# Two extra weight-slab slots for the first experts: 23-slot ring, SBUF re-layout and smaller DMA scratch

A Trainium2 kernel in raw Bass, reviewed for correctness before it was run.

## The reference

~~~python
import math
import jax, jax.numpy as jnp
from jax import lax
import numpy as np
D_MODEL = 1024
BATCH = 1
SEQ = 256
DEPTH = 2
MEM_LEN = 256
EPS = 1e-6
SB_HEADS = 8
SB_HEAD_DIM = 64
SB_WIDTH = SB_HEADS * SB_HEAD_DIM
SB_BLOCK = 128
GLA_HEADS = 4
GLA_DK = 64
GLA_DV = 128
GLA_KW = GLA_HEADS * GLA_DK
GLA_VW = GLA_HEADS * GLA_DV
GLA_GATE_RANK = 16
GLA_GATE_TAU = 16.0
GLA_CHUNK = 64
CA_HEADS = 4
CA_HEAD_DIM = 128
CA_WIDTH = CA_HEADS * CA_HEAD_DIM
N_BRANCH = 3
IN_SPLITS = (SB_WIDTH, SB_WIDTH, SB_WIDTH, GLA_KW, GLA_KW, GLA_VW, GLA_GATE_RANK, GLA_VW, CA_WIDTH, N_BRANCH * D_MODEL)
IN_WIDTH = 3 * SB_WIDTH + 2 * GLA_KW + 2 * GLA_VW + GLA_GATE_RANK + CA_WIDTH + N_BRANCH * D_MODEL
D_FF = 2816
N_EXPERTS = 8
TOP_K = 2
D_FF_EXPERT = 3584
N_DENSE = (DEPTH + 1) // 2
N_MOE = DEPTH // 2
kernel_name = 'hybrid_sb_gla_memxattn_moe_trunk'
def rms_norm(x, g):
    xf = x.astype(jnp.float32)
    y = xf * lax.rsqrt(jnp.mean(xf * xf, axis=-1, keepdims=True) + EPS)
    return (y * g.astype(jnp.float32)).astype(x.dtype)
def split_heads(t, n):
    b, s, w = t.shape
    return t.reshape(b, s, n, w // n).transpose(0, 2, 1, 3)
def merge_heads(t):
    b, h, s, d = t.shape
    return t.transpose(0, 2, 1, 3).reshape(b, s, h * d)
def stick_breaking_attention(q, k, v):
    s_len, d = q.shape[2], q.shape[3]
    scale = d ** -0.5
    outs = []
    for i in range(s_len // SB_BLOCK):
        q0 = i * SB_BLOCK
        q1 = q0 + SB_BLOCK
        qb = q[:, :, q0:q1].astype(jnp.float32)
        kb = k[:, :, :q1].astype(jnp.float32)
        z = jnp.einsum('bhtd,bhsd->bhts', qb, kb) * scale
        causal = jnp.arange(q1)[None, :] < jnp.arange(q0, q1)[:, None]
        log_beta = jax.nn.log_sigmoid(z)
        log_1m_beta = jnp.where(causal, log_beta - z, 0.0)
        tail = lax.cumsum(log_1m_beta, axis=3, reverse=True) - log_1m_beta
        w = jnp.where(causal, jnp.exp(log_beta + tail), 0.0)
        outs.append(jnp.einsum('bhts,bhsd->bhtd', w.astype(v.dtype), v[:, :, :q1]))
    return jnp.concatenate(outs, axis=2)
def gla_chunked(q, k, v, log_a):
    b_, h_, s_len, dk = q.shape
    dv = v.shape[-1]
    c = GLA_CHUNK
    n = s_len // c
    qf = q.astype(jnp.float32).reshape(b_, h_, n, c, dk) * (dk ** -0.5)
    kf = k.astype(jnp.float32).reshape(b_, h_, n, c, dk)
    vf = v.astype(jnp.float32).reshape(b_, h_, n, c, dv)
    cum = jnp.cumsum(log_a.astype(jnp.float32).reshape(b_, h_, n, c, dk), axis=3)
    cum_last = cum[:, :, :, -1:, :]
    q_dec = qf * jnp.exp(cum)
    k_inv = kf * jnp.exp(-cum)
    k_end = kf * jnp.exp(cum_last - cum)
    tri = jnp.tril(jnp.ones((c, c), dtype=bool))
    scores = jnp.where(tri, jnp.einsum('bhnid,bhnjd->bhnij', q_dec, k_inv), 0.0)
    o_intra = jnp.einsum('bhnij,bhnjv->bhniv', scores, vf)
    kv_chunk = jnp.einsum('bhnjd,bhnjv->bhndv', k_end, vf)
    decay_chunk = jnp.exp(cum_last[:, :, :, 0, :])
    def step(state, inp):
        dec, kv = inp
        return dec[..., None] * state + kv, state
    _, states = lax.scan(step, jnp.zeros((b_, h_, dk, dv), jnp.float32),
                         (jnp.moveaxis(decay_chunk, 2, 0), jnp.moveaxis(kv_chunk, 2, 0)))
    states = jnp.moveaxis(states, 0, 2)
    o_inter = jnp.einsum('bhnid,bhndv->bhniv', q_dec, states)
    return (o_intra + o_inter).reshape(b_, h_, s_len, dv).astype(v.dtype)
def memory_cross_attention(q, mk, mv):
    d = q.shape[-1]
    s = jnp.einsum('bhtd,bhmd->bhtm', q.astype(jnp.float32), mk.astype(jnp.float32)) * (d ** -0.5)
    p = jax.nn.softmax(s, axis=-1)
    return jnp.einsum('bhtm,bhmd->bhtd', p.astype(mv.dtype), mv)
def hybrid_mixer(x, mem, norm_g, w_in, sb_q_g, sb_k_g, gla_a_up, gla_a_b, gla_o_g, ca_q_g, ca_k_g,
                 mem_norm_g, w_mem_kv, w_br_sb, w_br_gla, w_br_ca, w_out):
    b_, s_len, dm = x.shape
    h = rms_norm(x, norm_g)
    proj = h @ w_in
    offsets = np.cumsum(IN_SPLITS)[:-1].tolist()
    sb_q, sb_k, sb_v, g_q, g_k, g_v, g_a, g_r, ca_q, gates = jnp.split(proj, offsets, axis=-1)
    q_a = rms_norm(split_heads(sb_q, SB_HEADS), sb_q_g)
    k_a = rms_norm(split_heads(sb_k, SB_HEADS), sb_k_g)
    o_a = merge_heads(stick_breaking_attention(q_a, k_a, split_heads(sb_v, SB_HEADS)))
    log_a = jax.nn.log_sigmoid((g_a @ gla_a_up + gla_a_b).astype(jnp.float32)) / GLA_GATE_TAU
    o_b = gla_chunked(split_heads(g_q, GLA_HEADS), split_heads(g_k, GLA_HEADS),
                      split_heads(g_v, GLA_HEADS), split_heads(log_a, GLA_HEADS))
    o_b = merge_heads(rms_norm(o_b, gla_o_g)) * jax.nn.silu(g_r)
    mkv = rms_norm(mem, mem_norm_g) @ w_mem_kv
    m_k, m_v = jnp.split(mkv, 2, axis=-1)
    q_c = rms_norm(split_heads(ca_q, CA_HEADS), ca_q_g)
    k_c = rms_norm(split_heads(m_k, CA_HEADS), ca_k_g)
    o_c = merge_heads(memory_cross_attention(q_c, k_c, split_heads(m_v, CA_HEADS)))
    g = jax.nn.sigmoid(gates.astype(jnp.float32)).astype(x.dtype).reshape(b_, s_len, N_BRANCH, dm)
    merged = g[:, :, 0] * (o_a @ w_br_sb) + g[:, :, 1] * (o_b @ w_br_gla) + g[:, :, 2] * (o_c @ w_br_ca)
    return merged @ w_out
def swiglu(h, w_gate_up, w_down):
    gt, up = jnp.split(h @ w_gate_up, 2, axis=-1)
    return (jax.nn.silu(gt) * up) @ w_down
def moe_swiglu(h, w_router, w_gate_up, w_down):
    b_, s_len, dm = h.shape
    t = h.reshape(-1, dm)
    logits = (t @ w_router).astype(jnp.float32)
    top_val, top_idx = lax.top_k(logits, TOP_K)
    top_w = jax.nn.softmax(top_val, axis=-1)
    combine = jnp.sum(jax.nn.one_hot(top_idx, N_EXPERTS, dtype=jnp.float32) * top_w[..., None], axis=1)
    combine = combine.astype(t.dtype)
    y = jnp.zeros_like(t)
    for e in range(N_EXPERTS):
        y = y + combine[:, e:e + 1] * swiglu(t, w_gate_up[e], w_down[e])
    return y.reshape(b_, s_len, dm)
def setup_inputs(seed: int = 0) -> dict:
    key = jax.random.key(seed)
    ks = jax.random.split(key, 24)
    f32 = jnp.float32
    L = DEPTH
    def nrm(k, shape, fan_in):
        return jax.random.normal(k, shape, f32) * (fan_in ** -0.5)
    def gain(k, shape):
        return 1.0 + 0.1 * jax.random.normal(k, shape, f32)
    return {
        'x': jax.random.normal(ks[0], (BATCH, SEQ, D_MODEL), f32),
        'mem': jax.random.normal(ks[1], (BATCH, MEM_LEN, D_MODEL), f32),
        'mix_norm_g': gain(ks[2], (L, D_MODEL)),
        'w_in': nrm(ks[3], (L, D_MODEL, IN_WIDTH), D_MODEL),
        'sb_q_g': gain(ks[4], (L, SB_HEAD_DIM)),
        'sb_k_g': gain(ks[5], (L, SB_HEAD_DIM)),
        'gla_a_up': nrm(ks[6], (L, GLA_GATE_RANK, GLA_KW), GLA_GATE_RANK),
        'gla_a_b': 0.1 * jax.random.normal(ks[7], (L, GLA_KW), f32),
        'gla_o_g': gain(ks[8], (L, GLA_DV)),
        'ca_q_g': gain(ks[9], (L, CA_HEAD_DIM)),
        'ca_k_g': gain(ks[10], (L, CA_HEAD_DIM)),
        'mem_norm_g': gain(ks[11], (L, D_MODEL)),
        'w_mem_kv': nrm(ks[12], (L, D_MODEL, 2 * CA_WIDTH), D_MODEL),
        'w_br_sb': nrm(ks[13], (L, SB_WIDTH, D_MODEL), SB_WIDTH),
        'w_br_gla': nrm(ks[14], (L, GLA_VW, D_MODEL), GLA_VW),
        'w_br_ca': nrm(ks[15], (L, CA_WIDTH, D_MODEL), CA_WIDTH),
        'w_out': nrm(ks[16], (L, D_MODEL, D_MODEL), D_MODEL),
        'ffn_norm_g': gain(ks[17], (L, D_MODEL)),
        'ff_w_gate_up': nrm(ks[18], (N_DENSE, D_MODEL, 2 * D_FF), D_MODEL),
        'ff_w_down': nrm(ks[19], (N_DENSE, D_FF, D_MODEL), D_FF),
        'moe_w_router': nrm(ks[20], (N_MOE, D_MODEL, N_EXPERTS), D_MODEL),
        'moe_w_gate_up': nrm(ks[21], (N_MOE, N_EXPERTS, D_MODEL, 2 * D_FF_EXPERT), D_MODEL),
        'moe_w_down': nrm(ks[22], (N_MOE, N_EXPERTS, D_FF_EXPERT, D_MODEL), D_FF_EXPERT),
    }
def reference(x, mem, mix_norm_g, w_in, sb_q_g, sb_k_g, gla_a_up, gla_a_b, gla_o_g, ca_q_g, ca_k_g,
              mem_norm_g, w_mem_kv, w_br_sb, w_br_gla, w_br_ca, w_out, ffn_norm_g,
              ff_w_gate_up, ff_w_down, moe_w_router, moe_w_gate_up, moe_w_down):
    for layer in range(DEPTH):
        x = x + hybrid_mixer(x, mem, mix_norm_g[layer], w_in[layer], sb_q_g[layer], sb_k_g[layer],
                             gla_a_up[layer], gla_a_b[layer], gla_o_g[layer], ca_q_g[layer], ca_k_g[layer],
                             mem_norm_g[layer], w_mem_kv[layer], w_br_sb[layer], w_br_gla[layer],
                             w_br_ca[layer], w_out[layer])
        h = rms_norm(x, ffn_norm_g[layer])
        j = layer // 2
        if layer % 2 == 0:
            x = x + swiglu(h, ff_w_gate_up[j], ff_w_down[j])
        else:
            x = x + moe_swiglu(h, moe_w_router[j], moe_w_gate_up[j], moe_w_down[j])
    return x
_drawn_inputs = setup_inputs
def setup_inputs(seed=0):
    import zlib
    import numpy as np
    out = dict(_drawn_inputs(seed))
    spreads = {}
    factors = {'ca_q_g': 2.844}
    for name, (base, spread) in spreads.items():
        noise = np.random.default_rng([zlib.crc32(name.encode()), seed]).standard_normal(out[name].shape)
        drawn = base * np.exp(spread * noise) if base else spread * noise
        out[name] = __import__('jax').numpy.asarray(drawn.astype(out[name].dtype))
    for name, factor in factors.items():
        out[name] = (out[name] * factor).astype(out[name].dtype)
    return out
~~~

## The kernel before

This version passed the check below.

Parts that the change does not touch are left out, as marked.

~~~python
from contextlib import ExitStack
import concourse.bass as bass
from concourse import mybir
F32 = mybir.dt.float32
F32R = mybir.dt.float32r
I32 = mybir.dt.int32
U32 = mybir.dt.uint32
ALU = mybir.AluOpType
ACT = mybir.ActivationFunctionType
AX = mybir.AxisListType
P = 128
SEQ, DM, MEM = 256, 1024, 256
NT = SEQ // P
KT = DM // P
LAYERS = 2
EPS = 1e-6
BW = 512
SB_HEADS, SB_DH = 8, 64
GLA_HEADS, GLA_DK, GLA_DV, GLA_CHUNK, GATE_RANK, GATE_TAU = 4, 64, 128, 64, 16, 16.0
CA_HEADS, CA_DH = 4, 128
BRANCHES = 3
D_FF, EXPERTS, D_EXP = 2816, 8, 3584
C_SBQ, C_SBK, C_SBV, C_GQK, C_GV = 0, BW, 2 * BW, 3 * BW, 4 * BW
C_GA = C_GV + GLA_HEADS * GLA_DV
C_GR = C_GA + GATE_RANK
C_CAQ = C_GR + GLA_HEADS * GLA_DV
C_GATE = C_CAQ + CA_HEADS * CA_DH
SLAB = 1024
RAW, SPLIT = 5, 5
AHEAD = SPLIT - 1
CA_DELAY = 4
GROUP = 4
EXP_SLAB = 2048
EXP_RAW, LOAD = 21, 3
SINGLE_SLOTS = 2
FF_BLOCKS = [(c, min(BW, D_FF - c)) for c in range(0, D_FF, BW)]
FF_PARTS = [FF_BLOCKS[:3], FF_BLOCKS[3:]]
FF_KT = 3 * BW // P
STEP = [(c, min(DM, D_EXP - c)) for c in range(0, D_EXP, DM)]
STEPS = len(STEP)
GU = [KT * 2 * w // EXP_SLAB for _, w in STEP]
DN = [w // P * DM // EXP_SLAB for _, w in STEP]
EXP_SLABS = sum(GU) + sum(DN)
SINGLE = SINGLE_SLOTS * EXP_SLABS
HT = DM // P
LANE, LANES = 32, 4
OUT = DM // LANES
HT_END = STEP[-1][1] // P
assert EXP_SLABS % EXP_RAW == 0 and EXP_RAW % LOAD == 0
def blocks_of(i):
    return BLOCKS_AT[i] if type(i) is int and i < len(BLOCKS_AT) else FEW_BLOCKS
def column(n):
    return slice(n, n + 1) if type(n) is int else bass.ds(n, 1)
def is_first(i):
    return type(i) is int and i == 0
WIDE_BLOCKS, FEW_BLOCKS = 3, 2
CAP, FEW = WIDE_BLOCKS * LANE, FEW_BLOCKS * LANE
BLOCKS_AT = (3, 2, 3, 2, 3, 3, 2)
FEW_SLOTS = EXPERTS - BLOCKS_AT.count(WIDE_BLOCKS)
RANK_OF_SLOT = (0, 1, 5, 2, 6, 7, 3, 4)
OVER = 6
SLOTS = EXPERTS + OVER
TURNS = 4
BIAS = 32
GAINS = 16 * LAYERS * 10
# ... lines 66 to 80 left out
def product_table(w_in, w_mem_kv, w_br, w_out, ff_gu, ff_down):
# ... lines 82 to 92 left out
    def cols(name, layer, w, c, width, lhs, taker, pair=None):
        if pair is None:
            pair = turn[0] % 2
            turn[0] += 1
# ... lines 97 to 127 left out
def trunk(nc, x_in, mem_in, mix_norm_g, w_in, sb_q_g, sb_k_g, gla_a_up, gla_a_b, gla_o_g, ca_q_g,
          ca_k_g, mem_norm_g, w_mem_kv, w_br_sb, w_br_gla, w_br_ca, w_out, ffn_norm_g, ff_gate_up,
          ff_down, moe_router, moe_slabs, out):
    table = product_table(w_in, w_mem_kv, (w_br_sb, w_br_gla, w_br_ca), w_out, ff_gate_up[0],
                          ff_down[0])
    flat = [s for p in table for s in p.slabs]
    PRE = len(flat)
    tokens = x_in[0].rearrange("(t p) d -> p t d", p=P)
    memory_in = mem_in[0].rearrange("(t p) d -> p t d", p=P)
    result = out[0].rearrange("(t p) d -> p t d", p=P)
    with ExitStack() as ctx:
        def sb(name, shape, dt=F32):
            return ctx.enter_context(nc.sbuf_tensor(name, shape, dt))
        def sem(name):
            return ctx.enter_context(nc.semaphore(name))
        xs = sb("xs", [P, NT, DM])
        head_gains = sb("head_gains", [P, LAYERS, 5])
        gaT = sb("gaT", [BIAS + 1, SEQ])
        ms = sb("ms", [P, 8])
        rstd = sb("rstd", [P, 8])
        hms, hrs = sb("hms", [P, 16]), sb("hrs", [P, 16])
        half = sb("half", [P, 16])
        nms, nrstd = sb("nms", [P, NT]), sb("nrstd", [P, NT])
        mem_rstd = sb("mem_rstd", [P, NT])
        ident = sb("ident", [P, P])
        neg_tri = sb("neg_tri", [P, P])
        neg_one = sb("neg_one", [P, P])
        cum_tri = sb("cum_tri", [P, P])
        rev_tri = sb("rev_tri", [P, P])
        token_no = sb("token_no", [P, NT, 2])
        slot_i = sb("slot_i", [1, 1 + EXPERTS + OVER], I32)
        topu = sb("topu", [P, NT, EXPERTS], U32)
        token_of = sb("token_of", [P, 1], I32)
        route_w = sb("route_w", [P, KT, EXPERTS])
        with ExitStack() as trunk_only:
            def early(name, shape, dt=F32):
                return trunk_only.enter_context(nc.sbuf_tensor(name, shape, dt))
            qT = early("qT", [P, 4, SEQ])
            kT = early("kT", [P, 4, SEQ])
            sv = early("sv", [P, NT, BW])
            gqk = early("gqk", [P, NT, BW])
            tok = early("tok", [P, NT, BW])
            sq = early("sq", [P, NT, BW])
            gv = early("gv", [P, NT, BW])
            gr = early("gr", [P, NT, BW])
            cqT = early("cqT", [P, CA_HEADS, SEQ])
            ckT = early("ckT", [P, CA_HEADS, MEM])
            scr = early("scr", [P, 5120])
            cv = early("cv", [P, NT, BW])
            gates = early("gates", [P, NT, DM])
            w_raw = early("w_raw", [P, RAW, SLAB])
            w_hi = early("w_hi", [P, SPLIT, SLAB], F32R)
            w_lo = early("w_lo", [P, SPLIT, SLAB], F32R)
            gain = early("gain", [P, DM])
            r1 = early("r1", [P, 8192], F32R)
            hn = early("hn", [P, NT, DM])
            xt0 = early("xt0", [P, 2, KT, SEQ], F32R)
            tri = early("tri", [P, 2, P], F32R)
            a_up = early("a_up", [BIAS + 1, LAYERS, GLA_HEADS * GLA_DK])
        exp_raw = sb("exp_raw", [P, EXP_RAW, EXP_SLAB])
        with nc.sbuf_tensor("xg_tok", [P, DM], F32) as xg_tok:
            pass
        yf = sb("yf", [P, DM])
        hs = sb("hs", [P, DM])
        xf = sb("xf", [P, KT, CAP])
        hf = sb("hf", [P, 2, 2 * WIDE_BLOCKS, P])
        sel = sb("sel", [P, NT, P])
        selT = sb("selT", [P, WIDE_BLOCKS, SEQ])
        small = sb("small", [P, 1536])
        exp_slots = [exp_raw[:, n, :] for n in range(EXP_RAW)]
        route_x = exp_raw[:, 19, :].rearrange("p (t k c) -> p t k c", t=NT, k=KT)
        xt1 = r1[:, 0:4096].rearrange("p (s k t) -> p s k t", s=2, k=KT)
        ot = [r1[:, 4096 + 2048 * i:6144 + 2048 * i].rearrange("p (s k t) -> p s k t", s=2, k=4)
              for i in range(2)]
        ht = r1[:, 0:2 * FF_KT * SEQ].rearrange("p (s k t) -> p s k t", s=2, k=FF_KT)
        sb_parts = r1[:, 6144:6144 + 2 * 768].rearrange("p (s h n) -> p s h n", s=2, h=2)
        def view(a, *dims):
            n = 1
            for d in dims:
                n *= d
            v = scr[:, a:a + n]
            names = "abc"[:len(dims)]
# ... lines 210 to 224 left out
        iota_c = rev_tri
        def sm(a, *dims):
            n = 1
            for d in dims:
                n *= d
            v = small[:, a:a + n]
            return v if len(dims) == 1 else v.rearrange("p (a b) -> p a b", b=dims[1])
        E = EXPERTS
        top = sm(16, NT, E)
        picks = small[:, 32:64].rearrange("p (c t e) -> p c t e", c=2, t=NT)
        pick1, pick2 = picks[:, 0], picks[:, 1]
        assign, topi = sm(64, NT, E), sm(80, NT, E)
        w1, w2, wd = sm(104, NT), sm(106, NT), sm(108, NT)
        over, oidx, ozero = sm(112, E), sm(120, E), sm(128, E)
        slotf = sm(144, 1 + SLOTS)
        count, key, rank, cap, few = (sm(240 + 8 * i, E) for i in range(5))
        base = sm(288, OVER)
        pos, comb = sm(296, NT, E), sm(312, NT, E)
        ahead_of = sm(328, E, E)
        slot_pos, slot_comb = sm(400, NT, SLOTS + 1), sm(432, NT, SLOTS + 1)
        before, excess, start_at = sm(464, E), sm(472, E), sm(480, E)
        mk, mtmp = sm(496, SLOTS, E), sm(608, SLOTS, E)
        iota_e, rank_of_slot, order = sm(768, E), sm(776, E), sm(784, OVER)
        pa = ctx.enter_context(nc.psum_tensor("pa", [P, 4 * BW], F32))
        ps = ctx.enter_context(nc.psum_tensor("ps", [P, 4 * BW], F32))
        raw_ready = [sem(f"raw_ready{i}") for i in range(RAW)]
        hi_ready, lo_ready, slab_used = sem("hi_ready"), sem("lo_ready"), sem("slab_used")
        taken = {"act": sem("act_took"), "dve": sem("dve_took"), "rows": sem("tile_took")}
        tile_done, left_done = sem("tile_done"), sem("left_done")
        side_ready, side_free = sem("side_ready"), sem("side_free")
        first_tile = [sem("mem_tile0_loaded"), sem("mem_tile1_loaded")]
        mem_reloaded, first_gain = sem("mem_reloaded"), sem("first_gain")
        x_loaded, gain_loaded, gains_loaded = (sem(n) for n in (
            "x_loaded", "gain_loaded", "gains_loaded"))
        consts = sem("consts")
        norm_sq, norm_ms, norm_rs, norm_done = (sem(f"norm_{n}") for n in ("sq", "ms", "rs", "done"))
        turn_ready, turn_hi, turn_lo = sem("turn_ready"), sem("turn_hi"), sem("turn_lo")
        head_ms, head_rs, head_scaled, head_done = (sem(f"head_{n}") for n in (
            "ms", "rs", "scaled", "done"))
        sb_sp, sb_uu, sb_um, sb_min, sb_exp, sb_wm, sb_hi, sb_tri, sb_u_hi, sb_u_lo = (
            sem(f"sb_{n}") for n in ("softplus", "u", "u_masked", "arg", "weight", "weight_masked",
                                     "hi", "tri", "u_hi", "u_lo"))
        gla_lg, gla_la, gla_exp, gla_dec, gla_sc, gla_zero, gla_mask, gla_state, \
            gla_o, gla_scaled, gla_hi = (sem(f"gla_{n}") for n in (
                "lg", "la", "exp", "dec", "scores", "zero", "masked", "states", "o",
                "scaled", "hi"))
        ca_max, ca_exp, ca_scaled, ca_pt, ca_ptv, ca_hi = (sem(f"ca_{n}") for n in (
            "max", "exp", "scaled", "pT_act", "pT_dve", "hi"))
        branch_lo = sem("branch_lo")
        merge_step = sem("merge_step")
        ff_h, ff_hi, ff_lo = (sem(f"ff_{n}") for n in ("h", "hi", "lo"))
        act_step, dve_step, pool_step = sem("act_step"), sem("dve_step"), sem("pool_step")
        r_const, r_assign, r_gap, r_wd, r_table = (sem(f"route_{n}") for n in (
            "consts", "assigned", "gap", "weights", "table"))
        route_loaded, route_h, route_turned, route_act, route_dve, route_logit, route_pos, \
            route_count = (sem(f"route_{n}") for n in (
                "w_loaded", "h", "turned", "x_act", "x_dve", "logits", "positions", "counts"))
        h_stored = sem("h_stored")
        sel_ready, token_found, token_ready, token_seen, token_loaded = (sem(n) for n in (
            "sel_ready", "token_found", "token_ready", "token_seen", "token_loaded"))
        gathered, x_act, x_dve, selt_turned, selt_ready = (sem(n) for n in (
            "gathered", "x_act", "x_dve", "selt_turned", "selt_ready"))
        e_silu, e_h, e_turned, e_act, e_dve, y_ready, scattered, added = (sem(n) for n in (
            "e_silu", "e_h", "e_turned", "e_act", "e_dve", "y_ready", "scattered", "added"))
        stored, tail_scattered = sem("stored"), sem("tail_scattered")
        first_ready = [sem(f"first_ready{i}") for i in range(EXP_RAW)]
        more_ready = [sem(f"more_ready{i}") for i in range(EXP_RAW // LOAD)]
        end_ready = [sem(f"end_ready{i}") for i in range(LOAD)]
        END = EXP_SLABS - LOAD
        def load_ready(i, j):
            if j % EXP_RAW == END % EXP_RAW:
                return i * 16
            return i * (16 * EXP_SLABS // EXP_RAW) + 16 * (j // EXP_RAW)
        def wait_slab(pe, i, j):
            if type(i) is int and i * EXP_SLABS + j < SINGLE:
                pe.wait_ge(first_ready[j % EXP_RAW], 16 * ((i * EXP_SLABS + j) // EXP_RAW + 1))
            elif j >= END:
                pe.wait_ge(end_ready[j - END], i * 16 + 16)
            elif j % LOAD == 0:
                pe.wait_ge(more_ready[j % EXP_RAW // LOAD], load_ready(i, j))
        def lanes_wide(s):
            return STEP[s][1] // LANES
        def hidden_tiles(s):
            return lanes_wide(s) // P
        def turned_hidden(s):
            dst = ps[:, DM:2 * DM] if s < STEPS - 1 else pa[:, 3 * BW:4 * BW]
            return dst.rearrange("p (m c) -> p m c", c=P)
        def gate_up(s, h, blocks):
            w = lanes_wide(s)
            return pa[:, 0:blocks * BW].rearrange("p (b c) -> p b c", c=BW)[:, :, h * w:(h + 1) * w]
        def hidden_rows(s, blocks):
            w = lanes_wide(s)
            return hs[:, 0:blocks * w].rearrange("p (b c) -> p b c", c=w)
        def dve_number(i, s):
            wide = sum(b == WIDE_BLOCKS for b in BLOCKS_AT[:i])
            return wide * (STEPS - 1) + s + 1
        def lane(a, g):
# ... lines 322 to 328 left out
        h_rows = nc.dram_tensor("h_rows", [SEQ, DM], F32)
# ... lines 330 to 334 left out
        def in_order(side_work, product, alone):
# ... lines 336 to 343 left out
            def finish(name=None):
                while waiting and (name is None or any(n == name for n, _ in waiting)):
                    side()
            alone["start"]()
# ... lines 348 to 370 left out
        NORMED = ("mem_k", "sb_q", "sb_k", "ca_q")
# ... lines 372 to 401 left out
        def after_norm(p):
            return p is first_gate
        def last_out(p):
            return p.name == "out" and p.layer == LAYERS - 1
        def first_out(p):
            return p.name == "out" and p.layer == 0
        LEFT, RIGHT = slice(0, BW), slice(BW, DM)
        LEFT_K, RIGHT_K = slice(0, KT // 2), slice(KT // 2, KT)
# ... lines 410 to 424 left out
            return sum(len(FF_PARTS[i]) for i in range([q for q in table if q.name == "ff_down"]
                                                       .index(p)))
        def hidden_tile(p):
            c = [q for q in table if q.name == "ff_up"].index(p)
            part = [x for x in FF_PARTS if FF_BLOCKS[c] in x][0]
            return (FF_BLOCKS[c][0] - part[0][0]) // P
        @block.sync
        def _(sp):
            sp.dma_start(hn[:, 0, :], memory_in[:, 0, :]).then_inc(first_tile[0], 16)
            sp.dma_start(gain[:, :], mem_norm_g[0].rearrange("(o d) -> o d", o=1)
                         .broadcast_to([P, DM])).then_inc(first_gain, 16)
            sp.dma_start(hn[:, 1, :], memory_in[:, 1, :]).then_inc(first_tile[1], 16)
            EARLY = {20: 1, 16: 1, 15: 1, 13: 1, 12: 1, 10: 1, 4: 1, 3: 1, 2: 1, 1: 2}
            branch1 = [p for p in table if p.name == "branch1"][-1]
            last_gate = [p for p in table if p.name == "gate1"][-1]
            def first_slabs():
                for j in (0, 1, 2, 3, 4, 20, 5, 6, 7, 17, 18, 9, 10, 11, 12, 13, 14, 15, 8, 16, 19):
                    if j == 0:
                        sp.wait_ge(branch_lo, BRANCHES + 1)
                    elif j == 1:
                        sp.wait_ge(branch_lo, BRANCHES + 2)
                    elif j == 4:
                        sp.wait_ge(ca_max, LAYERS)
                    elif j == 20:
                        sp.wait_ge(slab_used, branch1.end)
                    elif j == 5:
                        sp.wait_ge(branch_lo, BRANCHES + 3)
                    elif j == 17:
                        sp.wait_ge(slab_used, last_gate.end)
                    elif j == 9:
                        sp.wait_ge(lo_ready, PRE)
                    elif j == 11:
                        sp.wait_ge(slab_used, PRE)
                    elif j == 8:
                        sp.wait_ge(norm_done, NT * 3 * LAYERS)
                    elif j == 19:
                        sp.wait_ge(route_logit, NT)
                    sp.dma_start(exp_slots[j], moe_slabs[0, j // LOAD, :, j % LOAD, :])\
                        .then_inc(first_ready[j], 16)
                    yield
            def single_slabs(e, i, js):
                for j in js:
                    sp.wait_ge(slab_used, i * EXP_SLABS + (PRE + j + 1 - EXP_RAW))
                    sp.dma_start(exp_slots[j % EXP_RAW], moe_slabs[bass.ds(e, 1), j // LOAD, :, j % LOAD, :]
                                 .rearrange("e p n -> (e p) n"))\
                        .then_inc(first_ready[j % EXP_RAW], 16)
            def expert_slabs(e, i, begin=0):
                for j in range(begin, END, LOAD):
                    sp.wait_ge(slab_used, i * EXP_SLABS + (PRE + j + LOAD - EXP_RAW))
                    n = j % EXP_RAW
                    sp.dma_start(exp_raw[:, n:n + LOAD, :].rearrange("p a n -> p (a n)"),
                                 moe_slabs[bass.ds(e, 1), j // LOAD]
                                 .rearrange("e p a n -> (e p) (a n)"))\
                        .then_inc(more_ready[n // LOAD], 16)
                for j in range(END, EXP_SLABS):
                    sp.wait_ge(slab_used, i * EXP_SLABS + (PRE + j + 1 - EXP_RAW))
                    sp.dma_start(exp_slots[j % EXP_RAW], moe_slabs[bass.ds(e, 1), j // LOAD, :, j % LOAD, :]
                                 .rearrange("e p n -> (e p) n"))\
                        .then_inc(end_ready[j - END], 16)
            first = first_slabs()
            for s, src in enumerate(flat):
# ... lines 486 to 492 left out
                dst = raw_slot(s)[:, 0:sizes[s]]
                if len(src.shape) == 3:
                    dst = dst.rearrange("p (k n) -> p k n", k=src.shape[1])
                sp.dma_start(dst, src).then_inc(raw_ready[s % RAW], 16)
                for _ in range(EARLY.get(PRE - s, 0)):
                    next(first)
            for _ in first:
                pass
            for n in range(EXP_RAW // LOAD):
                sp.sem_inc(more_ready[n], load_ready(SINGLE_SLOTS, n * LOAD) - 16)
            for n in range(LOAD):
                sp.sem_inc(end_ready[n], SINGLE_SLOTS * 16)
            single_slabs(0, 0, range(EXP_RAW, EXP_SLABS))
            sp.wait_ge(r_table, 1)
            slots = sp.value_load(slot_i[0:1, 0:1], min_val=EXPERTS, max_val=SLOTS)
            e = sp.value_load(slot_i[0:1, 2:3], min_val=0, max_val=EXPERTS - 1)
            single_slabs(e, 1, range(EXP_SLABS))
            with sp.Fori(2, slots) as i:
                e = sp.value_load(slot_i[0:1, bass.ds(i + 1, 1)], min_val=0, max_val=EXPERTS - 1)
                expert_slabs(e, i)
            for t in range(NT):
                sp.wait_ge(added, slots * NT + (t + 1))
                sp.dma_start(result[:, t, :], xs[:, t, :]).then_inc(stored, 16)
            sp.wait_ge(stored, NT * 16)
        @block.gpsimd
        def _(pool):
            steps = 0
            def link(ins):
                nonlocal steps
                steps += 1
# ... lines 523 to 538 left out
            def mixer_constants():
                link(pool.memset(a_up[:, :, :], 0.0))
                for l in range(LAYERS):
# ... lines 542 to 547 left out
                    for r in (0, GATE_RANK):
                        pool.dma_start(a_up[r:r + GATE_RANK, l, :], gla_a_up[l])\
                            .then_inc(gains_loaded, 16)
                    pool.dma_start(a_up[BIAS:BIAS + 1, l, :], gla_a_b[l]
                                   .rearrange("(o d) -> o d", o=1)).then_inc(gains_loaded, 16)
                link(pool.memset(gaT[:, :], 0.0))
                link(pool.memset(gaT[BIAS:BIAS + 1, :], 1.0))
                link(pool.memset(neg_tri[:, :], -1.0))
                link(pool.memset(neg_one[:, :], -1.0))
                link(pool.memset(cum_tri[:, :], 1.0 / GATE_TAU))
                link(pool.memset(rev_tri[:, :], 1.0 / GATE_TAU))
                link(pool.affine_select(out=neg_tri[:, :], in_=neg_tri[:, :], compare_op=ALU.is_ge,
                                        fill=0.0, base=0, pattern=[[-1, P]], channel_multiplier=1))
                link(pool.affine_select(out=cum_tri[:, :], in_=cum_tri[:, :], compare_op=ALU.is_ge,
                                        fill=0.0, base=0, pattern=[[1, P]], channel_multiplier=-1))
                link(pool.affine_select(out=rev_tri[:, :], in_=rev_tri[:, :], compare_op=ALU.is_gt,
# ... lines 564 to 697 left out
            def fetch_tokens(i):
                pool.wait_ge(token_ready, i + 1)
                pool.sem_inc(token_seen, 1)
                pool.indirect_dma_start(
                    out=xg_tok[:, :], out_offset=None, in_=h_rows[:, :],
                    in_offset=bass.IndirectOffsetOnAxis(ap=token_of[:, 0:1], axis=0),
                    bounds_check=SEQ - 1, oob_is_err=False).then_inc(token_loaded, 16)
            fetch_tokens(0)
            pool.wait_ge(r_table, 1)
# ... lines 707 to 710 left out
        def _(act):
# ... lines 712 to 717 left out
            def split(s):
                act.wait_ge(raw_ready[s % RAW], 16 * (s // RAW + 1))
                if s >= SPLIT:
                    act.wait_ge(slab_used, s - SPLIT + 1)
                n = sizes[s]
                dst, raw = w_hi[:, s % SPLIT, 0:n], raw_slot(s)[:, 0:n]
# ... lines 724 to 806 left out
            def product(p, side, finish):
# ... lines 808 to 811 left out
                if p.taker != "act":
                    return
                act.wait_ge(slab_used, p.end)
                l = p.layer
                first_memory = l == 0 and p.name in ("mem_k", "mem_v")
# ... lines 817 to 992 left out
            def output(n, blocks):
                act.wait_ge(slab_used, n * EXP_SLABS + PRE)
                act.activation(yf[:, 0:blocks * OUT], ps[:, 0:blocks * OUT], ACT.Copy)\
                    .then_inc(y_ready, 1)
            def expert(i, blocks, blocks_ago, blocks_next):
# ... lines 998 to 1005 left out
                for s in range(STEPS):
                    if s > 0:
                        hidden(s - 1)
                    used += GU[s]
                    act.wait_ge(slab_used, used)
                    act.activation(hidden_rows(s, blocks), gate_up(s, 0, blocks), ACT.Silu)\
                        .then_inc(e_silu, 1)
# ... lines 1013 to 1030 left out
        def _(dve):
# ... lines 1032 to 1154 left out
            def take(p, t):
# ... lines 1156 to 1159 left out
                elif not last_out(p):
                    dve.wait_ge(slab_used, p.end)
                count = NT * (p.nth - 1) + t + 1
                if last_out(p) and t == NT - 1:
# ... lines 1164 to 1168 left out
                    route_scale(0, 1)
                    dve.wait_ge(slab_used, p.end)
                    dve.tensor_tensor(xs[:, t, RIGHT], pa[:, t * DM + BW:(t + 1) * DM],
                                      xs[:, t, RIGHT], ALU.add).then_inc(taken["rows"], 1)
# ... lines 1173 to 1201 left out
            def product(p, side, finish):
# ... lines 1203 to 1207 left out
                if p.taker != "dve":
                    return
                dve.wait_ge(slab_used, p.end)
                if p.name == "ff_up":
                    b = min(p.banks)
# ... lines 1213 to 1460 left out
            def slot_tables():
# ... lines 1462 to 1494 left out
                link(dve.tensor_reduce(slotf[:, 1:1 + SLOTS], mtmp, AX.X, ALU.add))
                dve.tensor_copy(slot_i[0:1, :], slotf[0:1, :]).then_inc(r_table, 1)
                dve.wait_ge(r_wd, 1)
                link(dve.tensor_scalar(w1, wd, 1.0, None, ALU.add))
# ... lines 1499 to 1538 left out
            def expert(i, blocks, blocks_next):
# ... lines 1540 to 1544 left out
                for s in range(STEPS):
# ... lines 1546 to 1551 left out
                    used += GU[s]
                    dve.wait_ge(slab_used, used)
                    dve.wait_ge(e_silu, i * STEPS + (s + 1))
                    dve.tensor_tensor(hidden_rows(s, blocks), gate_up(s, 1, blocks),
# ... lines 1556 to 1578 left out
        def _(pe):
# ... lines 1580 to 1586 left out
            norms = turns = ffs = 0
            def turn_tokens(normed, banks, t, first=False):
                nonlocal norms, turns
                if banks is ps and t == 0:
# ... lines 1591 to 1660 left out
            def product(p, side, finish):
                if p.name.startswith("branch"):
                    pe.wait_ge(branch_lo, BRANCHES * p.layer + int(p.name[-1]) + 1)
                lhs = lhs_of[p.lhs]
                b = min(p.banks)
# ... lines 1666 to 1708 left out
                def multiply_halves(group, t):
                    for c in range(2):
                        for i, n in enumerate(group):
# ... lines 1712 to 1717 left out
                            if c == 1:
                                ins.then_inc(slab_used, 1)
                            if (c, i) == (1, 1):
                                route_turn(1, (0, KT // 2), 2 * NT + 3)
# ... lines 1722 to 1724 left out
                for g, group in enumerate(p.groups):
                    if g not in p.by_tile:
                        if g == 0:
                            ready(range(NT))
                        multiply(group[0], range(NT)).then_inc(slab_used, 1)
                        side()
                        continue
                    for t in range(NT):
# ... lines 1733 to 1739 left out
                        for i, n in enumerate(group):
                            ins = multiply(n, [t])
                            last = n == group[-1]
                            if t == NT - 1:
                                ins.then_inc(slab_used, 1)
                            elif last and p.kind == "rows" and g == len(p.groups) - 1:
                                ins.then_inc(tile_done, 1)
# ... lines 1747 to 1975 left out
            def scatter(n, t, blocks, bank, at):
                for b in range(blocks):
                    for g in range(LANES):
                        c = g * BW + at
                        ins = mm(bank[:, c:c + OUT], lane(selT, g)[:, b, t * P:(t + 1) * P],
                                 lane(yf, g)[:, b * OUT:(b + 1) * OUT], b == 0 and at == 0,
                                 b == blocks - 1)
                return ins
            def scatter_slot(n, blocks):
                pe.wait_ge(selt_ready, n)
                pe.wait_ge(y_ready, n)
                for t in range(NT):
                    ins = scatter(n, t, blocks, ps, t * OUT)
                ins.then_inc(scattered, 1)
            def turn_choice(i, blocks):
                if not is_first(i):
                    pe.wait_ge(added, i * NT + NT)
                for b in range(blocks):
                    for t in range(NT):
                        for g in range(LANES):
                            at = DM + b * SEQ + t * P
                            ins = mm(lane(ps, g)[:, at:at + P], sel[:, t, b * LANE:(b + 1) * LANE],
# ... lines 1998 to 2005 left out
            def expert(i, blocks, blocks_ago):
                j = 0
                def gate_and_up(s, part):
                    nonlocal j
                    w = 2 * lanes_wide(s)
                    n = KT // GU[s]
                    for q in part:
                        wait_slab(pe, i, j)
                        for kk in range(n):
                            k = q * n + kk
                            if is_first(i) and (s, k) == (0, KT // 2):
                                pe.wait_ge(x_dve, 1)
                            for b in range(blocks):
                                for g in range(LANES):
                                    c = kk * LANES * w + g * w
                                    ins = mm(lane(pa, g)[:, b * BW:b * BW + w],
                                             xf[:, k, b * LANE:(b + 1) * LANE],
                                             exp_slots[j % EXP_RAW][:, c:c + w],
                                             k == 0, k == KT - 1)
                        ins.then_inc(slab_used, 1)
                        j += 1
                def turn_hidden(s):
                    pe.wait_ge(e_h, i * STEPS + (s + 1))
                    for m in range(blocks * hidden_tiles(s)):
                        ins = pe.transpose(turned_hidden(s)[:, m, :], hs[:, m * P:(m + 1) * P],
                                           ident[:, :])
                    ins.then_inc(e_turned, 1)
                def hidden_moved(s):
                    pe.wait_ge(e_act, i * STEPS + (s + 1))
                    if blocks == WIDE_BLOCKS and s < STEPS - 1:
                        pe.wait_ge(e_dve, dve_number(i, s))
                def down(s, part):
                    nonlocal j
                    hidden_moved(s)
                    tiles = hidden_tiles(s)
                    n = EXP_SLAB // DM
                    for q in part:
                        wait_slab(pe, i, j)
                        for kk in range(n):
                            k = q * n + kk
                            h, a = k // tiles, k % tiles
                            for b in range(blocks):
                                for g in range(LANES):
                                    c = kk * DM + g * OUT
                                    ins = mm(lane(ps, g)[:, b * OUT:(b + 1) * OUT],
                                             hf[:, s % 2, b * tiles + a, h * LANE:(h + 1) * LANE],
                                             exp_slots[j % EXP_RAW][:, c:c + OUT],
                                             s == 0 and k == 0 and b * OUT % BW == 0,
                                             s == STEPS - 1 and k == HT_END - 1)
                        ins.then_inc(slab_used, 1)
                        j += 1
                pe.wait_ge(x_act, i + 1)
                if not is_first(i):
                    pe.wait_ge(x_dve, i + 1)
                gate_and_up(0, range(GU[0]))
                if is_first(i):
                    turn_choice(i, blocks)
                else:
                    scatter_slot(i, blocks_ago)
# ... lines 2065 to 2091 left out
            pe.wait_ge(r_table, 1)
            slots = pe.value_load(slot_i[0:1, 0:1], min_val=EXPERTS, max_val=SLOTS)
            for i in range(1, len(BLOCKS_AT)):
                expert(i, blocks_of(i), blocks_of(i - 1))
            with pe.Fori(len(BLOCKS_AT), slots) as i:
                expert(i, FEW_BLOCKS, FEW_BLOCKS)
            pe.wait_ge(x_act, slots + 1)
            pe.wait_ge(x_dve, slots + 1)
            pe.wait_ge(selt_ready, slots)
            pe.wait_ge(y_ready, slots)
            for t, bank in enumerate((ps, pa)):
                scatter(slots, t, FEW_BLOCKS, bank, 0).then_inc(tail_scattered, 1)
_INS = ["x", "mem", "mix_norm_g", "w_in", "sb_q_g", "sb_k_g", "gla_a_up", "gla_a_b", "gla_o_g",
        "ca_q_g", "ca_k_g", "mem_norm_g", "w_mem_kv", "w_br_sb", "w_br_gla", "w_br_ca", "w_out",
        "ffn_norm_g", "ff_w_gate_up", "ff_w_down", "moe_w_router"]
def expert_slabs_in_order(gate_up, down):
    import numpy as np
    slabs = np.empty((EXPERTS, EXP_SLABS, P, EXP_SLAB), gate_up.dtype)
    j = 0
    def put(rows):
        nonlocal j
        n = rows.shape[1] * rows.shape[3] // EXP_SLAB
        slabs[:, j:j + n].reshape(EXPERTS, n, P, rows.shape[1] // n, rows.shape[3])[:] = \
            rows.reshape(EXPERTS, n, rows.shape[1] // n, P, rows.shape[3]).transpose(0, 1, 3, 2, 4)
        j += n
    def gate_and_up(s):
        c, w = STEP[s]
        both = gate_up.reshape(EXPERTS, KT, P, 2, D_EXP)[:, :, :, :, c:c + w]
        both = both.reshape(EXPERTS, KT, P, 2, LANES, w // LANES).transpose(0, 1, 2, 4, 3, 5)
        put(both.reshape(EXPERTS, KT, P, 2 * w))
    def rows_of_down(s):
        c, w = STEP[s]
        put(down[:, c:c + w].reshape(EXPERTS, w // P, P, DM))
    for s in range(STEPS):
        gate_and_up(s)
        if 0 < s:
            rows_of_down(s - 1)
    rows_of_down(STEPS - 1)
    slabs = slabs.reshape(EXPERTS, EXP_SLABS // LOAD, LOAD, P, EXP_SLAB)
    return np.ascontiguousarray(slabs.transpose(0, 1, 3, 2, 4))
def kernel(**inputs):
    import numpy as np
    from concourse import bacc
    from concourse.bass_utils import run_bass_kernel_spmd
    nc = bacc.Bacc("TRN2", target_bir_lowering=False, num_devices=1)
    arrays, args = {}, []
    for name in _INS + ["moe_slabs"]:
        if name == "moe_slabs":
            a = expert_slabs_in_order(np.asarray(inputs["moe_w_gate_up"])[0],
                                      np.asarray(inputs["moe_w_down"])[0])
        else:
            a = np.ascontiguousarray(inputs[name])
        arrays[f"in_{name}"] = a
        args.append(nc.dram_tensor(f"in_{name}", a.shape, mybir.dt.from_np(a.dtype),
                                   kind="ExternalInput").ap())
    out = nc.dram_tensor("out", [1, SEQ, DM], F32, kind="ExternalOutput").ap()
    trunk(nc, *args, out)
    return run_bass_kernel_spmd(nc, [arrays], core_ids=[0]).results[0]["out"]
~~~

## The change

The change lets more expert weights arrive before the MoE phase starts by giving the first two expert slots a ring of 23 slabs instead of 21. The two extra slabs live in `exp_extra`. Their space comes from a smaller descriptor scratch, from shrinking `hs` and `small`, and from moving `gaT` and `cum_tri` into the part of SBUF that is reused after the trunk. From the third expert slot on, the old 21-slab ring with grouped loads takes over, and its first trip waits for the last holder of each slot.

~~~diff
--- before.py
+++ after.py
@@ -31,9 +31,12 @@
 CA_DELAY = 4
 GROUP = 4
 EXP_SLAB = 2048
 EXP_RAW, LOAD = 21, 3
+EXTRA = 2
+FIRST_RAW = EXP_RAW + EXTRA
 SINGLE_SLOTS = 2
+DGE_SCRATCH = 4096
 FF_BLOCKS = [(c, min(BW, D_FF - c)) for c in range(0, D_FF, BW)]
 FF_PARTS = [FF_BLOCKS[:3], FF_BLOCKS[3:]]
 FF_KT = 3 * BW // P
 STEP = [(c, min(DM, D_EXP - c)) for c in range(0, D_EXP, DM)]
@@ -141,9 +144,8 @@
         def sem(name):
             return ctx.enter_context(nc.semaphore(name))
         xs = sb("xs", [P, NT, DM])
         head_gains = sb("head_gains", [P, LAYERS, 5])
-        gaT = sb("gaT", [BIAS + 1, SEQ])
         ms = sb("ms", [P, 8])
         rstd = sb("rstd", [P, 8])
         hms, hrs = sb("hms", [P, 16]), sb("hrs", [P, 16])
         half = sb("half", [P, 16])
@@ -151,9 +153,8 @@
         mem_rstd = sb("mem_rstd", [P, NT])
         ident = sb("ident", [P, P])
         neg_tri = sb("neg_tri", [P, P])
         neg_one = sb("neg_one", [P, P])
-        cum_tri = sb("cum_tri", [P, P])
         rev_tri = sb("rev_tri", [P, P])
         token_no = sb("token_no", [P, NT, 2])
         slot_i = sb("slot_i", [1, 1 + EXPERTS + OVER], I32)
         topu = sb("topu", [P, NT, EXPERTS], U32)
@@ -183,19 +184,23 @@
             hn = early("hn", [P, NT, DM])
             xt0 = early("xt0", [P, 2, KT, SEQ], F32R)
             tri = early("tri", [P, 2, P], F32R)
             a_up = early("a_up", [BIAS + 1, LAYERS, GLA_HEADS * GLA_DK])
+            gaT = early("gaT", [BIAS + 1, SEQ])
+            cum_tri = early("cum_tri", [P, P])
         exp_raw = sb("exp_raw", [P, EXP_RAW, EXP_SLAB])
         with nc.sbuf_tensor("xg_tok", [P, DM], F32) as xg_tok:
             pass
         yf = sb("yf", [P, DM])
-        hs = sb("hs", [P, DM])
+        hs = sb("hs", [P, WIDE_BLOCKS * STEP[0][1] // LANES])
         xf = sb("xf", [P, KT, CAP])
         hf = sb("hf", [P, 2, 2 * WIDE_BLOCKS, P])
         sel = sb("sel", [P, NT, P])
         selT = sb("selT", [P, WIDE_BLOCKS, SEQ])
-        small = sb("small", [P, 1536])
-        exp_slots = [exp_raw[:, n, :] for n in range(EXP_RAW)]
+        small = sb("small", [P, 768])
+        exp_extra = sb("exp_extra", [P, EXTRA, EXP_SLAB])
+        exp_slots = [exp_raw[:, n, :] for n in range(EXP_RAW)] + \
+            [exp_extra[:, n, :] for n in range(EXTRA)]
         route_x = exp_raw[:, 19, :].rearrange("p (t k c) -> p t k c", t=NT, k=KT)
         xt1 = r1[:, 0:4096].rearrange("p (s k t) -> p s k t", s=2, k=KT)
         ot = [r1[:, 4096 + 2048 * i:6144 + 2048 * i].rearrange("p (s k t) -> p s k t", s=2, k=4)
               for i in range(2)]
@@ -243,9 +248,9 @@
         ahead_of = sm(328, E, E)
         slot_pos, slot_comb = sm(400, NT, SLOTS + 1), sm(432, NT, SLOTS + 1)
         before, excess, start_at = sm(464, E), sm(472, E), sm(480, E)
         mk, mtmp = sm(496, SLOTS, E), sm(608, SLOTS, E)
-        iota_e, rank_of_slot, order = sm(768, E), sm(776, E), sm(784, OVER)
+        iota_e, rank_of_slot, order = sm(720, E), sm(728, E), sm(736, OVER)
         pa = ctx.enter_context(nc.psum_tensor("pa", [P, 4 * BW], F32))
         ps = ctx.enter_context(nc.psum_tensor("ps", [P, 4 * BW], F32))
         raw_ready = [sem(f"raw_ready{i}") for i in range(RAW)]
         hi_ready, lo_ready, slab_used = sem("hi_ready"), sem("lo_ready"), sem("slab_used")
@@ -286,19 +291,22 @@
             "gathered", "x_act", "x_dve", "selt_turned", "selt_ready"))
         e_silu, e_h, e_turned, e_act, e_dve, y_ready, scattered, added = (sem(n) for n in (
             "e_silu", "e_h", "e_turned", "e_act", "e_dve", "y_ready", "scattered", "added"))
         stored, tail_scattered = sem("stored"), sem("tail_scattered")
-        first_ready = [sem(f"first_ready{i}") for i in range(EXP_RAW)]
+        first_ready = [sem(f"first_ready{i}") for i in range(FIRST_RAW)]
         more_ready = [sem(f"more_ready{i}") for i in range(EXP_RAW // LOAD)]
         end_ready = [sem(f"end_ready{i}") for i in range(LOAD)]
         END = EXP_SLABS - LOAD
         def load_ready(i, j):
             if j % EXP_RAW == END % EXP_RAW:
                 return i * 16
             return i * (16 * EXP_SLABS // EXP_RAW) + 16 * (j // EXP_RAW)
+        def place(i, j):
+            n = i * EXP_SLABS + j if type(i) is int else SINGLE
+            return n % FIRST_RAW if n < SINGLE else j % EXP_RAW
         def wait_slab(pe, i, j):
             if type(i) is int and i * EXP_SLABS + j < SINGLE:
-                pe.wait_ge(first_ready[j % EXP_RAW], 16 * ((i * EXP_SLABS + j) // EXP_RAW + 1))
+                pe.wait_ge(first_ready[place(i, j)], 16 * ((i * EXP_SLABS + j) // FIRST_RAW + 1))
             elif j >= END:
                 pe.wait_ge(end_ready[j - END], i * 16 + 16)
             elif j % LOAD == 0:
                 pe.wait_ge(more_ready[j % EXP_RAW // LOAD], load_ready(i, j))
@@ -433,13 +441,13 @@
             sp.dma_start(hn[:, 0, :], memory_in[:, 0, :]).then_inc(first_tile[0], 16)
             sp.dma_start(gain[:, :], mem_norm_g[0].rearrange("(o d) -> o d", o=1)
                          .broadcast_to([P, DM])).then_inc(first_gain, 16)
             sp.dma_start(hn[:, 1, :], memory_in[:, 1, :]).then_inc(first_tile[1], 16)
-            EARLY = {20: 1, 16: 1, 15: 1, 13: 1, 12: 1, 10: 1, 4: 1, 3: 1, 2: 1, 1: 2}
+            EARLY = {24: 1, 20: 1, 16: 1, 15: 1, 13: 1, 12: 1, 10: 1, 4: 1, 3: 1, 2: 1, 1: 2}
             branch1 = [p for p in table if p.name == "branch1"][-1]
             last_gate = [p for p in table if p.name == "gate1"][-1]
             def first_slabs():
-                for j in (0, 1, 2, 3, 4, 20, 5, 6, 7, 17, 18, 9, 10, 11, 12, 13, 14, 15, 8, 16, 19):
+                for j in (22, 0, 1, 2, 3, 4, 20, 5, 6, 7, 17, 18, 9, 10, 11, 12, 13, 14, 15, 21, 8, 16, 19):
                     if j == 0:
                         sp.wait_ge(branch_lo, BRANCHES + 1)
                     elif j == 1:
                         sp.wait_ge(branch_lo, BRANCHES + 2)
@@ -463,15 +471,20 @@
                         .then_inc(first_ready[j], 16)
                     yield
             def single_slabs(e, i, js):
                 for j in js:
-                    sp.wait_ge(slab_used, i * EXP_SLABS + (PRE + j + 1 - EXP_RAW))
-                    sp.dma_start(exp_slots[j % EXP_RAW], moe_slabs[bass.ds(e, 1), j // LOAD, :, j % LOAD, :]
+                    sp.wait_ge(slab_used, i * EXP_SLABS + (PRE + j + 1 - FIRST_RAW))
+                    sp.dma_start(exp_slots[place(i, j)], moe_slabs[bass.ds(e, 1), j // LOAD, :, j % LOAD, :]
                                  .rearrange("e p n -> (e p) n"))\
-                        .then_inc(first_ready[j % EXP_RAW], 16)
-            def expert_slabs(e, i, begin=0):
-                for j in range(begin, END, LOAD):
-                    sp.wait_ge(slab_used, i * EXP_SLABS + (PRE + j + LOAD - EXP_RAW))
+                        .then_inc(first_ready[place(i, j)], 16)
+            def last_holder(j):
+                return max(n for n in range(SINGLE) if n % FIRST_RAW == j)
+            def expert_slabs(e, i):
+                for j in range(0, END, LOAD):
+                    if type(i) is int and j < EXP_RAW:
+                        sp.wait_ge(slab_used, PRE + 1 + max(last_holder(j + n) for n in range(LOAD)))
+                    else:
+                        sp.wait_ge(slab_used, i * EXP_SLABS + (PRE + j + LOAD - EXP_RAW))
                     n = j % EXP_RAW
                     sp.dma_start(exp_raw[:, n:n + LOAD, :].rearrange("p a n -> p (a n)"),
                                  moe_slabs[bass.ds(e, 1), j // LOAD]
                                  .rearrange("e p a n -> (e p) (a n)"))\
@@ -501,14 +514,16 @@
             for n in range(EXP_RAW // LOAD):
                 sp.sem_inc(more_ready[n], load_ready(SINGLE_SLOTS, n * LOAD) - 16)
             for n in range(LOAD):
                 sp.sem_inc(end_ready[n], SINGLE_SLOTS * 16)
-            single_slabs(0, 0, range(EXP_RAW, EXP_SLABS))
+            single_slabs(0, 0, range(FIRST_RAW, EXP_SLABS))
             sp.wait_ge(r_table, 1)
             slots = sp.value_load(slot_i[0:1, 0:1], min_val=EXPERTS, max_val=SLOTS)
             e = sp.value_load(slot_i[0:1, 2:3], min_val=0, max_val=EXPERTS - 1)
             single_slabs(e, 1, range(EXP_SLABS))
-            with sp.Fori(2, slots) as i:
+            e = sp.value_load(slot_i[0:1, 3:4], min_val=0, max_val=EXPERTS - 1)
+            expert_slabs(e, SINGLE_SLOTS)
+            with sp.Fori(SINGLE_SLOTS + 1, slots) as i:
                 e = sp.value_load(slot_i[0:1, bass.ds(i + 1, 1)], min_val=0, max_val=EXPERTS - 1)
                 expert_slabs(e, i)
             for t in range(NT):
                 sp.wait_ge(added, slots * NT + (t + 1))
@@ -2019,9 +2034,9 @@
                                 for g in range(LANES):
                                     c = kk * LANES * w + g * w
                                     ins = mm(lane(pa, g)[:, b * BW:b * BW + w],
                                              xf[:, k, b * LANE:(b + 1) * LANE],
-                                             exp_slots[j % EXP_RAW][:, c:c + w],
+                                             exp_slots[place(i, j)][:, c:c + w],
                                              k == 0, k == KT - 1)
                         ins.then_inc(slab_used, 1)
                         j += 1
                 def turn_hidden(s):
@@ -2048,9 +2063,9 @@
                                 for g in range(LANES):
                                     c = kk * DM + g * OUT
                                     ins = mm(lane(ps, g)[:, b * OUT:(b + 1) * OUT],
                                              hf[:, s % 2, b * tiles + a, h * LANE:(h + 1) * LANE],
-                                             exp_slots[j % EXP_RAW][:, c:c + OUT],
+                                             exp_slots[place(i, j)][:, c:c + OUT],
                                              s == 0 and k == 0 and b * OUT % BW == 0,
                                              s == STEPS - 1 and k == HT_END - 1)
                         ins.then_inc(slab_used, 1)
                         j += 1
@@ -2132,9 +2147,10 @@
 def kernel(**inputs):
     import numpy as np
     from concourse import bacc
     from concourse.bass_utils import run_bass_kernel_spmd
-    nc = bacc.Bacc("TRN2", target_bir_lowering=False, num_devices=1)
+    nc = bacc.Bacc("TRN2", target_bir_lowering=False, num_devices=1,
+                   dynamic_dma_scratch_size=DGE_SCRATCH)
     arrays, args = {}, []
     for name in _INS + ["moe_slabs"]:
         if name == "moe_slabs":
             a = expert_slabs_in_order(np.asarray(inputs["moe_w_gate_up"])[0],
~~~

## The check

The check is the build for the chip, then a run in the instruction-level simulator with its race detector on. The run must end, and the outputs must be finite and agree with the reference within bounds. The ways it can end:

A. it passes
B. a data race: two accesses to the same memory (SBUF, PSUM or DRAM) that nothing orders, a PSUM bank conflict among them
C. a semaphore race: a wait that different increments can meet, or an increment or clear that is not ordered with a wait and can change what the wait sees
D. deadlock or hang: instructions wait on each other for ever, whether the build finds the cycle, the simulator stops, or the run times out
E. NaN or inf turns up in an output or on the way
F. wrong values: finite, but they differ from the reference by more than the check allows
G. a read of memory that was never written or still holds another tile's data, or an access out of bounds
H. the build refuses the kernel: no space, an operand or instruction that the hardware rules do not allow, or a check of the builder such as low-precision accumulation
I. the chip stops the program with an error

## The review, before the run

**Ring arithmetic.** `GU` sums to 28 and `DN` to 14, so `EXP_SLABS` = 42 and `SINGLE` = 84. Slab n < 84 sits at n % 23, and its wait is `16 * (n // 23 + 1)` on `first_ready[n % 23]`. `first_slabs` lists all of 0..22 exactly once. `single_slabs` waits for PRE + n + 1 - 23, which is the release of slab n - 23. Loader and both matmul readers index through `place`. Safe.

**Hand-over to 21 slots.** The last holders of slots 0..14 are slabs 69..83, and those of 15..20 are 61..66. Group 0 therefore waits for PRE + 72, group 12 for PRE + 84 and group 15 for PRE + 64. All cover the true last reader, and every load they need is issued earlier on SP, so there is no cycle. From j = 21 the old formula is right. `slot_i[0:1, 3:4]` is slot 2's expert, and `Fori` starts at 3.

**Semaphore totals.** `more_ready[0]` starts at 48 and gains 16, meeting `load_ready(2, 0)` = 64. `more_ready[6]` starts at 16 and meets 32. `end_ready` starts at 32 and meets 48. Two more semaphores are allocated.

**Space.** Counted from the start of `exp_raw`, the new layout ends at 211968 bytes per partition. The persistent tensors below it take about 11 KB. The sum is near 223 KB, against 229376 - 4096 = 225280. The Trainium skill, "SBUF — State Buffer", gives the 224 KiB and the normal 16 KiB descriptor carveout. The gather moves 128 rows, so a 4 KiB scratch looks sufficient, but no shown line proves it.

**Extra slots over trunk buffers.** The early region ends at 201216. Slot 22 covers 203776..211968 and touches nothing early, so its unguarded load at `EARLY` 24 is fine. Slot 21 covers 195584..203776: the tail of `xt0`, then `tri`, `a_up`, `gaT` and `cum_tri`. It is issued after `sp.wait_ge(slab_used, PRE)`, so PE has finished the trunk products.

**Shrunk tensors.** `hs` needs 3 * 256 = 768 columns and has them. `xf` now covers the last 1 KiB of `hn[:, 1, :]`. It is filled from gathered rows, which depend on the routing, so the old reads should be over.

**Least trusted: the route constants in `small`.** The old `small` began at 193536, and `xt0` ends at 196608. Column 768 of the old `small` was therefore exactly the first byte of `tri`. `iota_e`, `rank_of_slot` and `order` at 768..790 lay wholly in `tri`, which is free once stick-breaking attention of layer 1 is done. Neighbouring fields are packed tightly up to column 720, so the jump to 768 looks like a placement that keeps these constants out of `xt0`.

The new `small` is at 192512..195584. Column 720 is byte 195392, which is inside `xt0[:, 1, 6, :]`. Slots 17 and 18 hold `xt1` and are released at `last_gate.end`, so the merged activations of the last `out` product must use `xt0`. That range is written during the merge and read by PE until `slab_used` reaches PRE, well after `tri` is dead.

The diff moves the addresses but changes no wait on the engine that writes these constants. `iota_c = rev_tri` suggests that Pool builds them once the attention and GLA masks are finished. No shown Pool line waits for the end of the `out` product. The Trainium skill, "Trainium Architecture — The Big Picture", says that engines order each other only through semaphores. If the old wait covers only `tri` and `rev_tri`, Pool's writes now race with the low-half writes to `xt0` or with PE's reads. The writers are in omitted lines, so this is an inference; a wait past PRE there would make it safe.

**Numerics.** The expert arithmetic and its order are unchanged.

Chances: A 37, B 45, C 2, D 3, E 2, F 3, G 2, H 5, I 1.
Forecast: B.

## The result

The version failed with a data race.

~~~text
RaceCondition: Single-core race (core 0)
WRITE(small) without proper synchronization with prior op WRITE(xt0) which is DVE instruction #450, but this WRITE is only synchronized with DVE instructions through #447.
Prior Instruction I-3885 : DVE TensorTensor wait:S[turn_hi]>=14 out=[dt.float32r@xt0_set+2176:[[4096, 128], [256, 8], [1, 128]]] in=[dt.float32@ps_set+1024:[[2048, 128], [1, 1024]], dt.float32@xt0_set+128:[[4096, 128], [256, 8], [1, 128]]] op=AluOpType.subtract  update:S[turn_lo]++1
Current Instruction I-1355 :  PL Memset wait:S[pool_step]>=33 out=[dt.float32@small_set+728:[[768, 128], [1, 1]]] mode=Const constant=0  update:S[pool_step]++1
~~~

## The repair

A later version passed the same check. Against the failing version:

~~~diff
--- before.py
+++ after.py
@@ -185,27 +185,28 @@
             xt0 = early("xt0", [P, 2, KT, SEQ], F32R)
             tri = early("tri", [P, 2, P], F32R)
             a_up = early("a_up", [BIAS + 1, LAYERS, GLA_HEADS * GLA_DK])
             gaT = early("gaT", [BIAS + 1, SEQ])
             cum_tri = early("cum_tri", [P, P])
         exp_raw = sb("exp_raw", [P, EXP_RAW, EXP_SLAB])
         with nc.sbuf_tensor("xg_tok", [P, DM], F32) as xg_tok:
             pass
         yf = sb("yf", [P, DM])
-        hs = sb("hs", [P, WIDE_BLOCKS * STEP[0][1] // LANES])
+        hs = sb("hs", [P, DM])
         xf = sb("xf", [P, KT, CAP])
         hf = sb("hf", [P, 2, 2 * WIDE_BLOCKS, P])
         sel = sb("sel", [P, NT, P])
         selT = sb("selT", [P, WIDE_BLOCKS, SEQ])
+        exp_extra0 = sb("exp_extra0", [P, EXP_SLAB])
         small = sb("small", [P, 768])
-        exp_extra = sb("exp_extra", [P, EXTRA, EXP_SLAB])
+        exp_extra1 = sb("exp_extra1", [P, EXP_SLAB])
         exp_slots = [exp_raw[:, n, :] for n in range(EXP_RAW)] + \
-            [exp_extra[:, n, :] for n in range(EXTRA)]
+            [exp_extra0[:, :], exp_extra1[:, :]]
         route_x = exp_raw[:, 19, :].rearrange("p (t k c) -> p t k c", t=NT, k=KT)
         xt1 = r1[:, 0:4096].rearrange("p (s k t) -> p s k t", s=2, k=KT)
         ot = [r1[:, 4096 + 2048 * i:6144 + 2048 * i].rearrange("p (s k t) -> p s k t", s=2, k=4)
               for i in range(2)]
         ht = r1[:, 0:2 * FF_KT * SEQ].rearrange("p (s k t) -> p s k t", s=2, k=FF_KT)
         sb_parts = r1[:, 6144:6144 + 2 * 768].rearrange("p (s h n) -> p s h n", s=2, h=2)
         def view(a, *dims):
             n = 1
             for d in dims:
~~~

## Which parts matter

Each of these was run through the same check:

- only the part of the repair at lines 194 to 194 (from `hs = sb("hs", [P, WIDE_BLOCKS * STEP[0][1] // LANES])`) of the failing version: failed with a data race, as before
- only the part of the repair at lines 199 to 202 (from `small = sb("small", [P, 768])`) of the failing version: read memory that it had not written, or went out of bounds ("RuntimeError: Attempt to read data for sbuf tensor hn (id: 43) accessed memory that's potentially conflicting with /   - xf (line 143, ")

## Why

**The fault.** The routing constants in `small` moved from a dead tensor onto a live one, and Pool's wait did not move with them. Two changed lines do this. `iota_e, rank_of_slot, order = sm(720, E), sm(728, E), sm(736, OVER)` moves the fields down. `hs = sb("hs", [P, WIDE_BLOCKS * STEP[0][1] // LANES])` moves `small` down by 1024 bytes.

**Layout.** Bytes are per partition, counted from the start of the shared region, with allocations taken as consecutive.

- Early side: `hn` is 172032..180224, `xt0` is 180224..196608, and `tri` starts at 196608.
- Before the change, `small` began at 193536. Column 768 was therefore byte 196608, the first byte of `tri`.
- After the change, `small` begins at 192512. Column 728 is byte 195424, which is element 3800 of `xt0`, or `xt0[:, 1, 6, 216]`.

**The message.** The prior write starts at `xt0_set+2176` with pattern `[256, 8], [1, 128]`. That is the low half of token tile 1, and element 3800 = 2176 + 6 * 256 + 88 lies inside it. The Pool write is at `small_set+728` with `constant=0`, the first entry of `rank_of_slot` (`RANK_OF_SLOT` begins with 0).

The colliding write is DVE instruction #450, and Pool is ordered only through #447. So DVE's write may come before or after Pool's. If it comes after, it replaces a routing constant. If it comes before, Pool's zero replaces a low part of the activations.

`turn_hi>=14` fits tile 1 of the merged activations of layer 1, if layer 0 makes four two-tile turns and layer 1 two before it. The lines that would prove this count are omitted.

**The repair.** Two groups of lines do different work.

- Lines 199 to 202 put `exp_extra0` in front of `small`. With `hs` at full width, `selT` ends at 193536, slot 21 takes 193536..201728, and `small` starts at 201728. The early region ends at 201216, so `small` shares no byte with any trunk tensor. This is a cure: the aliasing is gone, and no wait had to change. Slot 21 still lies over old trunk memory, but its load follows `sp.wait_ge(slab_used, PRE)`. Slot 22 starts at 204800, clear of the early region.
- `hs = sb("hs", [P, DM])` removes a second conflict. With the short `hs`, `xf` started at 179200 and covered the last 1024 bytes of `hn`. At full width `xf` starts at 180224, exactly where `hn` ends.

The part runs agree. Restoring only `hs` leaves column 728 at byte 196448, still inside `xt0` (element 4056), and the data race remains. Reordering only `small` and the extra slots stops on a read of `hn` that conflicts with `xf`. The failing version had that same `xf`/`hn` overlap, but the race was reported first. Both parts are needed.

**Not involved.** The repair keeps `place`, the 23-slot ring, `last_holder`, the waits in `expert_slabs`, `DGE_SCRATCH`, and the move of `gaT` and `cum_tri`.

**Not settled.** The Pool lines that write the constants are omitted, so which wait covers DVE through #447 is not visible. The second message is cut short. It does not show which read of `hn` failed, what had written `xf`, or whether that is a true ordering error or only the simulator's view of who owns the bytes. A wait on Pool past slab `PRE` instead of the new layout was not run, and it would not touch the `xf`/`hn` overlap.

## On a chip

The race can do harm on a chip: the two tensors are the same SBUF bytes, so by timing either a routing constant or a low part of the `xt0` activations is overwritten, with wrong values as the likely outcome. This rests on the address arithmetic and on the Trainium skill, "Trainium Architecture — The Big Picture", which says engines synchronise only through semaphores. For the `hn`/`xf` conflict nothing shown settles whether a chip would go wrong.

## The review in hindsight

The review forecast B and named the place. The deciding step was computing byte addresses on both sides of the change: "Column 768 of the old `small` was therefore exactly the first byte of `tri`", then "Column 720 is byte 195392, which is inside `xt0[:, 1, 6, :]`". It joined this to the fact that no wait on the writing engine changed. The tool reported column 728, 32 bytes further on in the same row of `xt0`.

One suspicion was closed without proof. The review saw that "`xf` now covers the last 1 KiB of `hn[:, 1, :]`" and passed it with "so the old reads should be over". That assumed that everything reading `hn` precedes every write of `xf`, through the gather. No quoted wait orders the last read of `hn` before the first write of `xf`. The run with only `small` and the extra slots reordered failed on exactly this pair. The arithmetic already showed a new overlap: the old `xf` began at the byte where `hn` ended. That match deserved the same weight as the match between column 768 and `tri`, and the place belonged among the open doubts.

## What to carry to other kernels

When tensors share SBUF by being freed and allocated again, resizing one tensor shifts the later ones, possibly onto different old tensors. Recompute the byte range of each later tensor before and after, and for each new overlap find the wait that orders the old accesses before the new ones. If an old boundary falls exactly on the edge of another tensor, treat that placement as possibly load-bearing: both failures of the check seen here came from shifting such a boundary. Check the first writes of small constants as well as the large buffers, since any tensor beneath an early write must be dead by then.
